# A change to a kernel

A Trainium2 kernel in raw Bass. Each change is traced through the code before it is run; then its result is given, and at the end why.

## The inputs

From the reference program:

~~~python
D_MODEL = 1024
BATCH = 1
SEQ = 512
DEPTH = 2
GRID_W = 64
CTX_LEN = 256
N_EVEN = (DEPTH + 1) // 2
N_ODD = DEPTH // 2
EPS = 1e-6
ML_HEADS = 4
ML_DK = 64
ML_DV = 128
ML_CHUNK = 64
SC_WIDTH = D_MODEL // 2
CONV_K = 3
HYB_SIZES = (ML_HEADS * ML_DK, ML_HEADS * ML_DK, ML_HEADS * ML_DV, ML_HEADS * ML_DV, 4 * ML_HEADS, SC_WIDTH, SC_WIDTH, SC_WIDTH)
HYB_IN = sum(HYB_SIZES)
HYB_OUT = ML_HEADS * ML_DV + SC_WIDTH
ATT_HEADS = 16
KV_HEADS = 4
HEAD_DIM = 64
ATT_IN = (ATT_HEADS + 2 * KV_HEADS) * HEAD_DIM
Q_BLOCK = 128
ROPE_THETA = 10000.0
MLP_HIDDEN = 4 * D_MODEL
D_MIX = D_MODEL
D_POOL = D_MIX // 2
D_SGU = D_MIX // 2
POOL_WINDOWS = (2, 4, 8, 16)
N_POOL_GROUPS = len(POOL_WINDOWS)
POOL_GROUP_DIM = D_POOL // N_POOL_GROUPS
CHUNK = 128
SGU_HEADS = 4
SGU_HEAD_DIM = D_SGU // SGU_HEADS
D_IN = D_POOL + 2 * D_SGU
D_FF = 2816
CONV_WIDTH = 3
N_MOD = 6
DEEPNORM_ALPHA = (2.0 * DEPTH) ** 0.25
DEEPNORM_BETA = (8.0 * DEPTH) ** -0.25
LN_EPS = 1e-5
def setup_inputs(seed=0):
    out = dict(first_inputs(seed))
    for name, value in second_inputs(seed + 1).items():
        if name != "x":
            out[name + "_2"] = value
    return out
def setup_inputs(seed=0):
    import zlib
    import numpy as np
    out = dict(_drawn_inputs(seed))
    spreads = {}
    factors = {'mlstm_norm_g': 4.865, 'q_norm_g': 8.0, 'k_norm_g': 8.0}
    for name, (base, spread) in spreads.items():
        noise = np.random.default_rng([zlib.crc32(name.encode()), seed]).standard_normal(out[name].shape)
        drawn = base * np.exp(spread * noise) if base else spread * noise
        out[name] = __import__('jax').numpy.asarray(drawn.astype(out[name].dtype))
    for name, factor in factors.items():
        out[name] = (out[name] * factor).astype(out[name].dtype)
    return out
~~~

## The kernel

This version passes the check below. Parts that the changes do not touch are left out, as marked.

~~~python
from contextlib import ExitStack
import numpy as np
import concourse.bass as bass
from concourse import mybir
ALU = mybir.AluOpType
ACT = mybir.ActivationFunctionType
AX = mybir.AxisListType
F32 = mybir.dt.float32
F32R = mybir.dt.float32r
P = 128
D = 1024
KD = D // P
NC, NX = 256, 512
NT = NC + NX
TT = NT // P
MH, DK, DV = 4, 64, 128
SCW = 512
HID = 4096
AH, KVH, HD = 16, 4, 64
FF = 2816
SGH = 4
GRID_W = 64
# ... lines 23 to 26 left out
GW = 36
PADW = NT + 4
N_HYB, N_OUT, N_MLP, N_ATT, N_MIX = 25, 8, 64, 12, 12
CH = 8
# ... lines 31 to 51 left out
VEC_AT, VEC_N = dict(_at), _n
C_ID, C_ONE, C_BD, C_ROT, C_MF, C_MB, C_TRI, C_RC = [P * i for i in range(8)]
# ... lines 54 to 72 left out
def wait(eng, sem, at):
    if not isinstance(at, At):
        at = At(at)
    if at.positive():
        eng.wait_ge(sem, at.value())
def build(nc, xin, cvec, wstream, adaw, firstw, vecs_d, consts_d, rope_d, poolw_d, sguw_d, rows_d, out):
    ctx = ExitStack()
    with ctx:
        def sb(name, shape, dt=F32, where=ctx):
            return where.enter_context(nc.sbuf_tensor(name, shape, dt))
        def sem(name):
            return ctx.enter_context(nc.semaphore(name))
        X = sb("X", [P, KD, NT])
# ... lines 86 to 90 left out
        VEC = sb("VEC", [P, VEC_N])
        CON = sb("CON", [P, CON_N])
        Junk = sb("Junk", [P, D])
        MOD = sb("MOD", [P, 2, 2, ADA])
        MRAW = sb("MRAW", [P, 2, 2, ADA])
        GAIN = sb("GAIN", [P, 2, 2, 2, KD])
        OFFS = sb("OFFS", [P, 2, KD])
        LNA = sb("LNA", [P, 4, KD])
# ... lines 99 to 101 left out
        ACOL = sb("ACOL", [P, TT, GW])
        small = sb("small", [P, 56])
        RCOL = small[:, 32:56]
        ident = CON[:, C_ID:C_ID + P]
# ... lines 106 to 112 left out
        HQ = sb("HQ", [P, 2, NT], where=hyb)
        HK = sb("HK", [P, 2, NT], where=hyb)
        p0 = ExitStack()
        FIRST = sb("FIRST", [P, N_FIRST, D], where=p0)
        p0.close()
        HV = sb("HV", [P, TT, MH * DV], where=hyb)
        SO = sb("SO", [P, MH, NT], where=hyb)
        CY = sb("CY", [P, 4, 772], where=hyb)
        RM = sb("RM", [P, NT], where=hyb)
        p1 = ExitStack()
        h0 = [sb("h0_hi", [P, KD, NT], F32R, p1), sb("h0_lo", [P, KD, NT], F32R, p1)]
        rows = [sb(f"rows{i}", [P, NT], where=p1) for i in range(3)]
        p1.close()
        pn = ExitStack()
        NUM = [sb("num_f", [P, MH, NT], where=pn), sb("num_b", [P, MH, NT], where=pn)]
# ... lines 128 to 130 left out
        Mb = sb("Mb", [P, NT], where=p2)
        MD = sb("MD", [P, NT], where=p2)
        DN = sb("DN", [P, NT], where=p2)
        p3 = ExitStack()
        PW = sum(NT - P * i for i in range(TT))
        PB = sb("PB", [P, 2, PW], where=p3)
# ... lines 137 to 144 left out
        att = ExitStack()
        AQ = sb("AQ", [P, 8, NX], where=att)
        AK = sb("AK", [P, 2, NT], where=att)
        AV = sb("AV", [P, TT, KVH * HD], where=att)
        p5 = ExitStack()
        h2 = [sb("h2_hi", [P, KD, NT], F32R, p5), sb("h2_lo", [P, KD, NT], F32R, p5)]
        ROPE = sb("ROPE", [P, 2, NX], where=p5)
        QN = sb("QN", [P, 2, NT], where=p5)
        RT = sb("RT", [P, NX], where=p5)
# ... lines 154 to 161 stand in the diff
        p6.close()
        att.close()
        p7 = ExitStack()
        h3 = [sb("h3_hi", [P, KD, NX], F32R, p7), sb("h3_lo", [P, KD, NX], F32R, p7)]
        hid1 = [sb("hid1_hi", [P, CH, NX], F32R, p7), sb("hid1_lo", [P, CH, NX], F32R, p7)]
        p7.close()
        p8 = ExitStack()
        hs = [sb("hs_hi", [P, KD, NX], F32R, p8), sb("hs_lo", [P, KD, NX], F32R, p8)]
        p9 = ExitStack()
        ms = [sb("ms_hi", [P, KD, NX], F32R, p9), sb("ms_lo", [P, KD, NX], F32R, p9)]
        PAD = 16
        PA = sb("PA", [P, SGH, PAD + NX], where=p9)
        PS = sb("PS", [P, 2, PAD + NX], where=p9)
        PO = sb("PO", [P, NX], where=p9)
        UG = sb("UG", [P, SGH, NX], where=p9)
        VT = sb("VT", [P, 4, NX], where=p9)
        SW = sb("SW", [P, SGH, P], where=p9)
        POW = sb("POW", [P, SGH, P], where=p9)
        ROW = sb("ROW", [P, 3, NX], where=p9)
        p9.close()
        hid2 = [sb("hid2_hi", [P, CH, NX], F32R, p8), sb("hid2_lo", [P, CH, NX], F32R, p8)]
        GP = sb("GP", [P, 2, 2 + NX], where=p8)
        CV = sb("CV", [P, 2, NX], where=p8)
        p8.close()
# ... lines 186 to 191 stand in the diff
        col_sigmoid, col_silu, first_done = map(sem, ("col_sigmoid", "col_silu", "first_done"))
        w_raw = [sem(f"w_raw{i}") for i in range(4)]
        ada_raw = [sem(f"ada_raw{i}") for i in range(2)]
        const_in, c2_in = map(sem, ("const_in", "c2_in"))
        x_in = [sem(f"x_in{i}") for i in range(2)]
        c_in, small_in, late_in, out_dma = map(sem, ("c_in", "small_in", "late_in", "out_dma"))
        w_hi, w_lo, tile_done = map(sem, ("w_hi", "w_lo", "tile_done"))
        tile_free = [sem(f"tile_free{i}") for i in range(2)]
        ada_used, silu_done, silu_ready = map(sem, ("ada_used", "silu_done", "silu_ready"))
        cb_free, mods, vlink = map(sem, ("cb_free", "mods", "vlink"))
        src_ready, hid_ready = map(sem, ("src_ready", "hid_ready"))
        sq_ready, acc_used, std_ready, rstd_ready, nt_ready, nhi_ready = map(
            sem, ("sq_ready", "acc_used", "std_ready", "rstd_ready", "nt_ready", "nhi_ready"))
        col_done, spread_done, var_ready, ln_f_ready = map(sem, ("col_done", "spread_done", "var_ready", "ln_f_ready"))
        gate_step, turned, turn_used = map(sem, ("gate_step", "turned", "turn_used"))
        cu_done, acol_ps, acol_ready = map(sem, ("cu_done", "acol_ps", "acol_ready"))
        m_ps, m_used, md_ready, d_ready, sc_done, p_ready, pv_done, num_used = map(
            sem, ("m_ps", "m_used", "md_ready", "d_ready", "sc_done", "p_ready", "pv_done", "num_used"))
        stab_in, stab_ready, den_read, den_ready, den_spread, den_spread_used, hrstd_ready, chi_ready = map(
            sem, ("stab_in", "stab_ready", "den_read", "den_ready", "den_spread", "den_spread_used", "hrstd_ready",
                  "chi_ready"))
        hsum_ready, hsq_ready, hstat_done, hstd_ready, ht_ready, hhi_ready = map(
            sem, ("hsum_ready", "hsq_ready", "hstat_done", "hstd_ready", "ht_ready", "hhi_ready"))
# ... lines 215 to 223 stand in the diff
            sem, ("v_var", "v_std", "v_normed", "tri_ready", "gated_ps", "gated_ready", "mix_hi"))
        ffconv0, ffconv, ffgelu, ffhi = map(sem, ("ffconv0", "ffconv", "ffgelu", "ffhi"))
        FULL, LAT = (0, NT), (NC, NT)
        def parts(rng):
            return [(0, NC), (NC, NT)] if rng == FULL else [(NC, NT)]
        S_N0, S_MIX, S_N1, S_N2, S_AO, S_N3 = range(6)
        def s_set(l, what):
            return 6 + 3 * l + what
        def freed(eng, t):
# ... lines 233 to 251 left out
        def _(sp):
# ... lines 253 to 255 left out
            for n in range(0, N_FIRST, 3):
                sp.dma_start(FIRST[:, n:n + 3, :], firstw[:, n:n + 3, :]).then_inc(first_in[n // 3], 16)
                if n == 0:
                    sp.dma_start(X[:, 0:4, :], xin[:, 0:4, :]).then_inc(x_in[0], 16)
                if n == 3:
                    sp.dma_start(CON[:, :], consts_d).then_inc(const_in, 16)
                    sp.dma_start(X[:, 4:8, :], xin[:, 4:8, :]).then_inc(x_in[1], 16)
# ... lines 263 to 285 left out
            sp.wait_ge(src_ready, 8 * S_N2 + 1)
            sp.dma_start(ROPE[:, :, :], rope_d).then_inc(late_in, 16)
            stream(T_ATT + 4, T_S)
            for l in range(2):
                t0 = T_S + l * N_S
                stream(t0, t0 + 4)
                sp.wait_ge(src_ready, 8 * s_set(l, 0) + 8)
# ... lines 293 to 296 left out
            for k in range(KD):
                sp.wait_ge(ln_x_ready, 8 * 3 + k + 1)
                sp.dma_start(out[:, k, :], X[:, k, NC:NT]).then_inc(out_dma, 16)
# ... lines 300 to 317 left out
        def _(pe):
# ... lines 319 to 331 left out
            def first_products(t, src, rng, sem, at, kt=KD, between=None):
                lag = 3 if rng == FULL else 4
                for n in range(kt + lag):
                    if between is not None:
                        between(n)
                    for e, k in ((0, n), (1, n - lag)):
# ... lines 338 to 344 left out
                        if e == 0:
                            pe.wait_ge(sem, (at + (k + 1)).value())
# ... lines 347 to 445 left out
            def scores(q, n):
                h, d = q // 2, q % 2
                kb = DK * (h % 2)
# ... lines 449 to 451 left out
                pe.matmul(G[0][:, 512 * (r % 2):512 * (r % 2) + b - a], HK[kb:kb + DK, h // 2, P * i:P * (i + 1)],
                          HQ[kb:kb + DK, h // 2, a:b], start=True, stop=True).then_inc(sc_done, 1)
            def values(q, n):
# ... lines 455 to 462 left out
                pe.matmul(G[1][row:row + 1, NC + a:NC + b], ones[:, 0:1], probs, start=n in (0, 1), stop=n in (2, 7),
                          skip_group_check=True)
# ... lines 465 to 503 left out
            first_products(At(T_HOUT), mixed, FULL, src_ready, At(8 * S_MIX), between=last_head)
# ... lines 505 to 510 left out
            def qk_stats(n, rng):
                pe.wait_ge(qk_sq, n + 1)
                wait(pe, qk_std, n)
                for a, b in parts(rng):
                    last = pe.matmul(ps(B4, a, b), blockones, SQ[:, n % 2, a:b], start=True, stop=True)
                last.then_inc(qk_stat, 1)
            def qk_rotate(n):
# ... lines 518 to 521 left out
                pe.matmul(B6[:, 0:NX], rotate, QN[:, n % 2, NC:NT], start=True, stop=True).then_inc(rot_done, 1)
            for t in range(N_ATT):
                rng = FULL if t < 4 else LAT
                if t == 0:
                    first_products(At(T_ATT), src, FULL, src_ready, At(8 * S_N2))
                elif t > 1:
                    product(At(T_ATT + t), src, rng)
                if 1 <= t < 3:
                    turn(4 + t - 1, 0, TT)
                if t >= 3:
                    qk_stats(t - 3, FULL if t - 3 < 2 else LAT)
                if t >= 4:
                    qk_rotate(t - 4)
# ... lines 535 to 582 stand in the diff
            for m in range(2, KD):
                product(At(T_AOUT + m), src, LAT)
            norm_stats(3, LAT)
            mlp(T_MLP1, h3, hid1, LAT, S_N3, H_M1)
            for l in range(2):
                t0 = T_S + l * N_S
                src = latent(hs)
                def pool_product(g):
                    pe.wait_ge(pooled, 4 * l + g + 1)
# ... lines 592 to 594 left out
                    if g >= 2:
                        pe.wait_ge(src_ready, 8 * s_set(l, 1) + g - 1)
                    pe.matmul(B6[:, 512 * (g % 2):512 * (g % 2) + NX], POW[:, g, :], PO[:, :], start=True,
                              stop=True).then_inc(pool_done, 1)
                def gate_product(h):
# ... lines 600 to 603 left out
                    for c in range(4):
                        last = pe.matmul(B4[:, 512 * (h % 2) + c * P:512 * (h % 2) + (c + 1) * P],
                                         VT[:, c, h * P:(h + 1) * P], SW[:, h, :], start=True, stop=True)
                    last.then_inc(gated_ps, 1)
                for t in range(N_MIX):
                    if t == 0:
                        first_products(At(t0), src, LAT, src_ready, At(8 * s_set(l, 0)))
                    elif t > 1:
                        product(At(t0 + t), src, LAT)
                    if 1 <= t < 5:
# ... lines 614 to 616 left out
                        for i in range(4):
                            last = pe.transpose(B6[:, i * P:(i + 1) * P], T[:, n % 2, i * P:(i + 1) * P], ident)
# ... lines 619 to 627 left out
                first_products(At(t0 + N_MIX), src, LAT, src_ready, At(8 * s_set(l, 1)))
# ... lines 629 to 646 left out
        def _(act):
            def split_hi(t):
                wait(act, w_raw[t % 4], (t // 4 + 1).times(16))
                wait(act, tile_done, t + -1)
                act.activation(Whi[:, t % 2, :], Wraw[:, t % 4, :], ACT.Copy).then_inc(w_hi, 1)
            def evac(t):
                split_hi(t + 2)
            def square(n, k, rng):
# ... lines 655 to 658 left out
                act.activation(dst[:, a:b], X[:, k, a:b], ACT.Square).then_inc(sq_ready, 1)
            def deviation(n, rng):
                c0, c1 = rng[0] // P, rng[1] // P
                act.wait_ge(col_done, n + 1)
                act.activation(RCOL[:, c0:c1], B4[:, c0:c1], ACT.Sqrt, scale=1.0 / D,
                               bias=VEC[:, VEC_AT["eps"]:VEC_AT["eps"] + 1]).then_inc(std_ready, 1)
            def norm(n, rng, par, which):
# ... lines 666 to 668 left out
                for k in range(KD):
                    act.wait_ge(nt_ready, 8 * n + k + 1)
                    for a, b in parts(rng):
                        v = 1 if a == 0 else 0
                        last = act.activation(dst[0][:, k, a - off:b - off], T[:, k % 2, a:b], ACT.Identity,
                                              bias=MOD[:, par, v, which * 24 + k:which * 24 + k + 1])
                    last.then_inc(nhi_ready, 1)
            def mlp(t0, hid, rng, h0_, after):
                a0, b0 = rng
                off = 0 if rng == FULL else NC
                def chunk(i):
                    for j in range(CH):
                        t = At(t0 + j, i, 16)
                        hn = At(h0_ + j, i, CH)
                        evac(t)
                        act.activation(T[:, j % 2, a0:b0], ps(G[t % 2], a0, b0), ACT.Relu).then_inc(
                            tile_free[t % 2], 1)
                        wait(act, hsq2_ready, hn + 1)
                        act.activation(hid[0][:, j, a0 - off:b0 - off], SQ[:, j % 2, a0:b0],
                                       ACT.Copy).then_inc(hidhi_ready, 1)
# ... lines 689 to 718 left out
            for t in range(N_HYB):
                evac(At(t))
                g = ps(G[t % 2], a, b)
                if t == 0:
                    gb = VEC_AT["gate_b"]
                    act.activation(rows[0][0:GW, :], g[0:GW, :], ACT.Identity,
                                   bias=VEC[0:GW, gb:gb + 1]).then_inc(gate_step, 1)
                    act.activation(rows[1][0:GW, :], g[64:64 + GW, :], ACT.Identity,
                                   bias=VEC[64:64 + GW, gb:gb + 1]).then_inc(tile_free[0], 1)
# ... lines 728 to 730 left out
                    act.activation(rows[2][0:GW, :], rows[2][0:GW, :], ACT.Exp, scale=-1.0).then_inc(gate_step, 1)
                    act.wait_ge(gate_step, 3)
                    act.activation(rows[2][0:GW, :], rows[2][0:GW, :], ACT.Ln, bias=1.0).then_inc(gate_step, 1)
                elif t < 3:
                    act.activation(HQ[:, t - 1, :], g, ACT.Copy).then_inc(tile_free[t % 2], 1)
                elif t < 5:
                    act.activation(HK[:, t - 3, :], g, ACT.Copy).then_inc(tile_free[t % 2], 1)
                elif t < 9:
                    n = t - 5
                    wait(act, turned, n - 1)
                    act.activation(T[:, n % 2, 0:NT], g, ACT.Copy).then_inc(tile_free[t % 2], 1)
                elif t < 13:
                    act.activation(SO[:, t - 9, :], g, ACT.Sigmoid).then_inc(tile_free[t % 2], 1)
                elif t < 21 and t % 2 == 1:
                    n = (t - 13) // 2
                    wait(act, cu_done, n - 1)
                    act.activation(SQ[:, n % 2, 0:NT], g, ACT.Copy).then_inc(tile_free[1], 1)
            act.wait_ge(acol_ps, 1)
            act.activation(ACOL[:, :, :], B4[:, 0:TT * GW].rearrange("p (i g) -> p i g", g=GW),
                           ACT.Copy).then_inc(acol_ready, 1)
            act.wait_ge(acol_ready, 1)
            def copy_max(q):
# ... lines 753 to 755 left out
                act.activation(Mb[:, :], ps(B4, 0, NT), ACT.Copy).then_inc(m_used, 1)
            def decays(q):
# ... lines 758 to 760 left out
                for n, (i, a, b, at) in enumerate(pieces(d)):
                    bias = ACOL[:, i, 32 * d + h:32 * d + h + 1]
# ... lines 763 to 777 left out
            def numerator(q):
                act.wait_ge(pv_done, q + 1)
                act.activation(NUM[q % 2][:, q // 2, :], ps(B6, 0, NT), ACT.Copy).then_inc(num_used, 1)
# ... lines 781 to 783 left out
            def head_deviation(h):
                act.wait_ge(hstat_done, h + 1)
                act.activation(RS[:, :], ps(B4, 0, NT), ACT.Sqrt, scale=1.0 / DV,
                               bias=VEC[:, VEC_AT["eps"]:VEC_AT["eps"] + 1]).then_inc(hstd_ready, 1)
            def head_upper(h):
                act.wait_ge(ht_ready, h + 1)
                act.activation(mixa[0][:, h, :], NUM[1][:, h, :], ACT.Copy).then_inc(hhi_ready, 1)
# ... lines 791 to 814 left out
            for j in range(4):
                act.activation(mixb[0][:, j, 0:NC], CY[:, j, 1:1 + NC], ACT.Copy)
                act.activation(mixb[0][:, j, NC:NT], CY[:, j, 3 + NC:3 + NT], ACT.Copy).then_inc(chi_ready, 1)
# ... lines 818 to 838 left out
            for t in range(N_ATT):
                evac(At(T_ATT + t))
                g = G[(T_ATT + t) % 2]
                if t < 2:
                    n = 4 + t
                    wait(act, turned, n - 1)
                    act.activation(T[:, n % 2, 0:NT], ps(g, 0, NT), ACT.Copy).then_inc(
                        tile_free[(T_ATT + t) % 2], 1)
                else:
# ... lines 848 to 852 left out
                    act.activation(T[:, n % 2, a:b], ps(g, a, b), ACT.Copy).then_inc(
# ... lines 854 to 857 left out
                    if n >= 1:
                        a, b = FULL if n - 1 < 2 else LAT
                        act.wait_ge(qk_stat, n)
                        wait(act, qk_n, n - 1)
                        act.activation(RS[:, a:b], ps(B4, a, b), ACT.Sqrt, scale=1.0 / HD,
                                       bias=VEC[:, VEC_AT["eps"]:VEC_AT["eps"] + 1]).then_inc(qk_std, 1)
            act.wait_ge(qk_stat, 10)
            act.wait_ge(qk_n, 9)
# ... lines 866 to 892 stand in the diff
                    freed(act, At(T_AOUT + m - 1))
                    square(3, m - 1, LAT)
            freed(act, At(T_AOUT + KD - 1))
            square(3, KD - 1, LAT)
            norm(3, LAT, 1, 1)
            def enter(k):
                if k == 0:
                    act.wait_ge(mods, 4)
                act.activation(T[:, k % 2, 0:NX], X[:, k, NC:NT], ACT.Identity, scale=GAIN[:, 0, 0, 0, k:k + 1],
                               bias=MOD[:, 0, 0, k:k + 1]).then_inc(ln_f_ready, 1)
                act.activation(hs[0][:, k, :], X[:, k, NC:NT], ACT.Identity, scale=GAIN[:, 0, 0, 0, k:k + 1],
                               bias=MOD[:, 0, 0, k:k + 1]).then_inc(ln_hi_ready, 1)
            mlp(T_MLP1, hid1, LAT, H_M1, enter)
            def layer_norm(n):
                act.wait_ge(var_ready, n + 1)
                act.activation(RCOL[:, 2:6], RCOL[:, 2:6], ACT.Sqrt,
                               bias=VEC[:, VEC_AT["ln_eps"]:VEC_AT["ln_eps"] + 1]).then_inc(std_ready, 1)
                for k in range(KD):
                    act.wait_ge(ln_t_ready, 8 * n + k + 1)
                    if n < 3:
                        scale, bias = GAIN[:, n // 2, 1, n % 2, k:k + 1], OFFS[:, n % 2, k:k + 1]
                        act.activation(hs[0][:, k, :], T[:, k % 2, 0:NX], ACT.Identity, scale=scale,
                                       bias=bias).then_inc(ln_hi_ready, 1)
                        if k >= 2:
                            act.wait_ge(src_ready, 8 * (s_set(n // 2, 2) if n % 2 == 0 else s_set(1, 0)) + k - 1)
                        act.activation(SQ[:, k % 2, 0:NX], T[:, k % 2, 0:NX], ACT.Identity, scale=scale,
                                       bias=bias).then_inc(ln_f_ready, 1)
                    act.activation(X[:, k, NC:NT], T[:, k % 2, 0:NX], ACT.Identity, scale=LNA[:, 0, k:k + 1],
                                   bias=LNA[:, 1, k:k + 1]).then_inc(ln_x_ready, 1)
            for l in range(2):
                t0 = T_S + l * N_S
                def pooled_upper(g):
                    act.wait_ge(pool_done, 4 * l + g + 1)
                    pscale = VEC_AT["pool_scale"] + 4 * l + g
                    act.activation(ms[0][:, g, :], B6[:, 512 * (g % 2):512 * (g % 2) + NX], ACT.Copy,
                                   scale=VEC[:, pscale:pscale + 1]).then_inc(mix_hi, 1)
                for t in range(N_MIX):
                    evac(At(t0 + t))
                    g = ps(G[(t0 + t) % 2], NC, NT)
# ... lines 932 to 938 left out
                    elif t < 8:
                        act.activation(PA[:, t - 4, PAD:PAD + NX], g, ACT.Copy).then_inc(free, 1)
                    else:
                        act.activation(UG[:, t - 8, :], g, ACT.Gelu_apprx_tanh).then_inc(free, 1)
                    if t == 6:
                        act.wait_ge(v_var, l + 1)
                        act.activation(small[:, 24:28], small[:, 16:24].rearrange("p (c s) -> p c s", s=2)[:, :, 1],
                                       ACT.Sqrt, bias=VEC[:, VEC_AT["ln_eps"]:VEC_AT["ln_eps"] + 1]).then_inc(v_std, 1)
# ... lines 947 to 949 left out
                for h in range(SGH):
                    act.wait_ge(gated_ready, 4 * l + h + 1)
                    act.activation(ms[0][:, 4 + h, :], T[:, h % 2, 0:NX], ACT.Copy).then_inc(mix_hi, 1)
# ... lines 953 to 961 left out
                def chunk(i, c0, n_up, last=False):
                    for j in range(n_up):
# ... lines 964 to 966 left out
                        act.activation(GP[:, j % 2, 2:2 + NX], ps(G[t % 2], NC, NT), ACT.Copy).then_inc(
# ... lines 968 to 972 left out
                        act.activation(hid2[0][:, j, :], SQ[:, j % 2, 0:NX], ACT.Copy).then_inc(ffhi, 1)
# ... lines 974 to 987 left out
        def _(dve):
            links = [0]
            def link(ins):
                links[0] += 1
                ins.then_inc(vlink, 1)
                dve.wait_ge(vlink, links[0])
            def split_lo(t):
                wait(dve, w_hi, t + 1)
                dve.tensor_tensor(Wlo[:, t % 2, :], Wraw[:, t % 4, :], Whi[:, t % 2, :].bitcast(F32),
                                  ALU.subtract).then_inc(w_lo, 1)
# ... lines 998 to 1030 left out
            def norm(n, rng, par, which):
# ... lines 1032 to 1035 left out
                dve.reciprocal(RCOL[:, c0:c1], RCOL[:, c0:c1]).then_inc(rstd_ready, 1)
# ... lines 1037 to 1066 left out
            def mlp(t0, hid, rng, h0_, par, ada_layer, ada_par, vectors, before, after):
                a0, b0 = rng
                off = 0 if rng == FULL else NC
                def chunk(i, c0):
# ... lines 1071 to 1077 left out
                    for j in range(CH):
                        t = At(t0 + 16 * c0 + j, i, 16)
                        hn = At(h0_ + CH * c0 + j, i, CH)
# ... lines 1081 to 1189 left out
            def mask_max(q):
# ... lines 1191 to 1193 left out
                dve.tensor_tensor(MD[:, :].rearrange("p (i t) -> p i t", t=P), Mb[:, :].rearrange("p (i t) -> p i t", t=P),
                                  mask.unsqueeze(1).broadcast_to([P, TT, P]), ALU.add).then_inc(md_ready, 1)
# ... lines 1196 to 1209 left out
            def divide(h, d):
# ... lines 1211 to 1213 left out
                dve.tensor_tensor(y, y, ps(B4, 0, NT), ALU.mult).then_inc(den_spread_used, 1)
# ... lines 1215 to 1217 left out
            def invert_std(h, a, b):
                dve.wait_ge(hstd_ready, h + 1)
                dve.reciprocal(RS[:, a:b], RS[:, a:b]).then_inc(hrstd_ready, 1)
# ... lines 1221 to 1225 left out
            def head_lower(h):
                dve.wait_ge(hhi_ready, h + 1)
                dve.tensor_tensor(mixa[1][:, h, :], NUM[1][:, h, :], mixa[0][:, h, :].bitcast(F32),
                                  ALU.subtract).then_inc(src_ready, 1)
            part = NT // 4
# ... lines 1231 to 1261 left out
            for j in range(4):
                dve.wait_ge(chi_ready, j + 1)
                dve.tensor_tensor(mixb[1][:, j, 0:NC], CY[:, j, 1:1 + NC], mixb[0][:, j, 0:NC].bitcast(F32), ALU.subtract)
                dve.tensor_tensor(mixb[1][:, j, NC:NT], CY[:, j, 3 + NC:3 + NT], mixb[0][:, j, NC:NT].bitcast(F32),
                                  ALU.subtract).then_inc(src_ready, 1)
# ... lines 1267 to 1293 left out
            def qk_finish(n):
# ... lines 1295 to 1297 left out
                link(dve.reciprocal(RS[:, a:b], RS[:, a:b]))
# ... lines 1299 to 1306 left out
                if n < 2:
                    dve.tensor_copy(AK[:, n, 0:NC], QN[:, n % 2, 0:NC])
            def qk_turn(n):
                dst = AK[:, n, NC:NT] if n < 2 else AQ[:, n - 2, :]
                link(dve.tensor_tensor(RT[:, :], QN[:, n % 2, NC:NT], ROPE[:, 0, :], ALU.mult))
                dve.wait_ge(rot_done, n + 1)
                link(dve.tensor_tensor(dst, B6[:, 0:NX], ROPE[:, 1, :], ALU.mult))
                dve.tensor_tensor(dst, dst, RT[:, :], ALU.add).then_inc(qk_ready, 1)
            link(dve.tensor_scalar(small[:, 0:1], vec("q_g"), HD ** -0.5, None, ALU.mult))
            for t in range(N_ATT):
                split_lo(At(T_ATT + t + 2))
                if 1 <= t < 3:
                    n = 4 + t - 1
                    dve.wait_ge(turned, n + 1)
                    dve.tensor_copy(AV[:, :, (n - 4) * P:(n - 3) * P],
                                    B6[:, 0:NT].rearrange("p (i c) -> p i c", c=P)).then_inc(turn_used, 1)
                if t == 4:
                    dve.wait_ge(late_in, 16)
                if t >= 3:
                    if t >= 4:
                        qk_turn(t - 4)
                    qk_finish(t - 3)
# ... lines 1329 to 1349 stand in the diff
                    add_squares(3, m - 1, LAT)
            add_squares(3, KD - 1, LAT)
            norm(3, LAT, 1, 1)
            def fold(l):
                add_bias(2 + l, l, 1, 0, ADA)
                link(dve.tensor_scalar(GAIN[:, l, 0, 0, :], MOD[:, l, 0, 8:16], 1.0, None, ALU.add))
                link(dve.tensor_scalar(GAIN[:, l, 0, 1, :], MOD[:, l, 0, 32:40], 1.0, None, ALU.add))
            def fold_norm(n, lng, lnb, ln, nxt, which):
# ... lines 1358 to 1365 left out
            def enter(k):
                dve.wait_ge(ln_f_ready, k + 1)
                dve.wait_ge(ln_hi_ready, k + 1)
                dve.tensor_tensor(hs[1][:, k, :], T[:, k % 2, 0:NX], hs[0][:, k, :].bitcast(F32),
                                  ALU.subtract).then_inc(src_ready, 1)
                dve.tensor_scalar(X[:, k, NC:NT], X[:, k, NC:NT], ALPHA, None, ALU.mult)
# ... lines 1372 to 1381 left out
            def layer_norm(n):
                l = n // 2
                mean, sqs = B4[:, 10:14], B4[:, 2:6]
# ... lines 1385 to 1387 left out
                link(dve.scalar_tensor_tensor(out=RCOL[:, 2:6], in0=sqs, scalar=1.0 / D, in1=RCOL[:, 16:20], op0=ALU.mult,
                                              op1=ALU.subtract))
                dve.tensor_scalar(RCOL[:, 2:6], RCOL[:, 2:6], 0.0, None, ALU.max).then_inc(var_ready, 1)
                dve.wait_ge(std_ready, 4 + n + 1)
                link(dve.reciprocal(RCOL[:, 2:6], RCOL[:, 2:6]))
                dve.tensor_tensor(RCOL[:, 10:14], RCOL[:, 10:14], RCOL[:, 2:6], ALU.mult).then_inc(rstd_ready, 1)
                dve.wait_ge(spread_done, 4 + n + 1)
                def scaled(k):
                    wait(dve, ln_x_ready, 8 * n + k - 1)
                    link(dve.tensor_tensor(T[:, k % 2, 0:NX], X[:, k, NC:NT], ps(B4, NC, NT), ALU.mult))
                    dve.tensor_tensor(T[:, k % 2, 0:NX], T[:, k % 2, 0:NX], ps(B6, NC, NT),
                                      ALU.subtract).then_inc(ln_t_ready, 1)
                scaled(0)
                for k in range(KD):
                    if k + 1 < KD:
                        scaled(k + 1)
                    if n < 3:
                        dve.wait_ge(ln_f_ready, 8 + 8 * n + k + 1)
                        dve.wait_ge(ln_hi_ready, 8 + 8 * n + k + 1)
                        dve.tensor_tensor(hs[1][:, k, :], SQ[:, k % 2, 0:NX], hs[0][:, k, :].bitcast(F32),
                                          ALU.subtract).then_inc(src_ready, 1)
            for l in range(2):
                t0 = T_S + l * N_S
                def pool_tokens(g, w):
# ... lines 1412 to 1423 left out
                    dve.tensor_tensor(PO[:, 0:16], small[:, 0:16], PA[:, g, PAD:PAD + 16], ALU.subtract).then_inc(pooled, 1)
                def pooled_lower(g):
                    dve.wait_ge(mix_hi, 8 * l + g + 1)
                    dve.scalar_tensor_tensor(out=ms[1][:, g, :], in0=B6[:, 512 * (g % 2):512 * (g % 2) + NX],
                                             scalar=vec("pool_scale", 4 * l + g), in1=ms[0][:, g, :].bitcast(F32),
                                             op0=ALU.mult, op1=ALU.subtract).then_inc(src_ready, 1)
                for t in range(N_MIX):
                    split_lo(At(t0 + t + 2))
                    if t == 0:
                        dve.wait_ge(src_ready, 8 * s_set(l, 0) + 8)
# ... lines 1434 to 1439 left out
                    if 1 <= t < 5:
                        n = 4 * l + t - 1
                        dve.wait_ge(v_turned, n + 1)
                        dve.tensor_copy(VT[:, :, (t - 1) * P:t * P],
                                        B6[:, 0:NX].rearrange("p (i c) -> p i c", c=P)).then_inc(v_turn_used, 1)
# ... lines 1445 to 1464 left out
                for h in range(SGH):
                    dve.wait_ge(gated_ps, 4 * l + h + 1)
                    freed(dve, At(t0 + 8 + h))
                    bias = ROW[:, 2, h * P:(h + 1) * P].unsqueeze(1).broadcast_to([P, 4, P])
# ... lines 1469 to 1473 left out
                    dve.tensor_tensor(ms[1][:, 4 + h, :], T[:, h % 2, 0:NX], ms[0][:, 4 + h, :].bitcast(F32),
                                      ALU.subtract).then_inc(src_ready, 1)
# ... lines 1476 to 1486 left out
                def chunk(i, c0, n_up, last=False):
# ... lines 1488 to 1491 left out
                    for j in range(n_up):
# ... lines 1493 to 1502 left out
                        def col(base):
# ... lines 1504 to 1623 left out
def rope():
    half = HD // 2
    inv = np.float32(10000.0) ** (-np.arange(0, half, 2, dtype=np.float32) / np.float32(half))
    t = np.arange(NX)
    row, col = (t // GRID_W).astype(np.float32), (t % GRID_W).astype(np.float32)
# ... lines 1629 to 1650 left out
~~~

## The check

Each version is built for the chip and then run in the instruction-level simulator with its race detector on. The run must end, and the outputs must be finite and agree with the reference within bounds. A version can fail by a data race, a semaphore race, a deadlock, NaN or inf, wrong values, a read of memory that it has not written, or a refusal by the build. The simulator fills memory that was never written with NaN and refuses most reads of bytes that still belong to an earlier tile.

## Change 1, to the kernel above

~~~diff
--- before.py
+++ after.py
@@ -154,8 +154,10 @@
         p5.close()
         p6 = ExitStack()
         ao = [sb("ao_hi", [P, KD, NX], F32R, p6), sb("ao_lo", [P, KD, NX], F32R, p6)]
-        PR = sb("PR", [P, 2, NT], where=p6)
-        PT = sb("PT", [P, 2, TT, NX], where=p6)
+        PR = sb("PR", [P, 4, NT], where=p6)
+        PT = sb("PT", [P, 2, 2 * TT, 2, P], where=p6)
+        RZ = sb("RZ", [P, NX], where=p6)
+        AO = sb("AO", [P, NX], where=p6)
         NM = sb("NM", [P, 64], where=p6)
         ZS = sb("ZS", [P, 64], where=p6)
         ZR = sb("ZR", [P, 64], where=p6)
@@ -186,6 +188,7 @@
         G = [ctx.enter_context(nc.psum_tensor(f"G{i}", [P, 1024], F32)) for i in range(2)]
         B4 = ctx.enter_context(nc.psum_tensor("B4", [P, 1024], F32))
         B6 = ctx.enter_context(nc.psum_tensor("B6", [P, 1024], F32))
+        SB = (G[0], G[1], B4)
         def ps(bank, a, b):
             return bank[:, NC + a:NC + b]
         first_in = [sem(f"first_in{i}") for i in range(N_FIRST // 3)]
@@ -215,9 +218,10 @@
         hsq2_ready, hidhi_ready = map(sem, ("hsq2_ready", "hidhi_ready"))
         qk_sq, qk_stat, qk_std, qk_n, rot_done, qk_ready = map(
             sem, ("qk_sq", "qk_stat", "qk_std", "qk_n", "rot_done", "qk_ready"))
-        as_done, amax_ready, aexp_done, aprob_ready, at_done, at_used, apv_done, ao_hi_ready = map(
-            sem, ("as_done", "amax_ready", "aexp_done", "aprob_ready", "at_done", "at_used", "apv_done",
+        as_done, amax_ready, aexp_done, at_done, at_used_act, at_used_dve, apv_done, ao_hi_ready = map(
+            sem, ("as_done", "amax_ready", "aexp_done", "at_done", "at_used_act", "at_used_dve", "apv_done",
                   "ao_hi_ready"))
+        az_ready, az_done, az_used, apv_used = map(sem, ("az_ready", "az_done", "az_used", "apv_used"))
         ln_hi_ready, ln_x_ready, ln_t_ready = map(sem, ("ln_hi_ready", "ln_x_ready", "ln_t_ready"))
         pooled, pool_done, v_turned, v_turn_used = map(sem, ("pooled", "pool_done", "v_turned", "v_turn_used"))
         v_var, v_std, v_normed, tri_ready, gated_ps, gated_ready, mix_hi = map(
@@ -535,48 +539,73 @@
             qk_stats(9, LAT)
             qk_rotate(8)
             qk_rotate(9)
-            def score(it):
-                j, b, qt = it // 8, it // 2 % 2, 2 * (it // 4 % 2) + it % 2
-                kb = HD * b
-                if it == 0:
+            def scores_of(n):
+                j, qt = n // 4, n % 4
+                if n == 0:
                     pe.wait_ge(qk_ready, 10)
                     pe.wait_ge(tile_free[0], (T_AOUT + 1) // 2)
                     pe.wait_ge(tile_free[1], T_AOUT // 2)
-                wait(pe, aexp_done, it - 1)
-                q = AQ[kb:kb + HD, j, qt * P:(qt + 1) * P]
-                pe.matmul(G[it % 2][:, 0:512], q, AK[kb:kb + HD, j // 4, 0:512], start=True, stop=True)
-                pe.matmul(G[it % 2][:, 512:NT], q, AK[kb:kb + HD, j // 4, 512:NT], start=True,
-                          stop=True).then_inc(as_done, 1)
-            def turn_probs(it):
-                pe.wait_ge(aprob_ready, it + 1)
-                wait(pe, at_used, it)
-                for i in range(TT):
-                    last = pe.transpose(B4[:, i * P:(i + 1) * P], PR[:, it % 2, i * P:(i + 1) * P], ident)
+                wait(pe, aexp_done, 2 * n - 1)
+                for a, b in ((0, 512), (512, NT)):
+                    for e in range(2):
+                        kb = HD * e
+                        last = pe.matmul(SB[(2 * n + e) % 3][:, a:b], AQ[kb:kb + HD, j, qt * P:(qt + 1) * P],
+                                         AK[kb:kb + HD, j // 4, a:b], start=True, stop=True)
+                        if b == NT:
+                            last.then_inc(as_done, 1)
+            def turn_probs(n, part):
+                pe.wait_ge(aexp_done, 2 * n + (1 if part == 0 else 2))
+                if part == 0:
+                    wait(pe, at_used_dve, 2 * n)
+                    wait(pe, az_used, (n - 1) // 4 if n > 4 else 0)
+                elif part == 1:
+                    pe.wait_ge(at_used_act, n + 1)
+                else:
+                    pe.wait_ge(at_used_dve, 2 * n + 1)
+                for u in range(4):
+                    e, i = divmod(4 * part + u, TT)
+                    last = pe.transpose(B6[:, u * P:(u + 1) * P], PR[:, (2 * n + e) % 4, i * P:(i + 1) * P], ident)
                 last.then_inc(at_done, 1)
-            def attend(r, part):
+            def spread_sums(j):
+                pe.wait_ge(az_ready, j + 1)
+                pe.wait_ge(at_used_dve, 2 * min(4 * j + 5, 2 * AH))
+                for qt in range(4):
+                    for e in range(2):
+                        col = 8 * j + 2 * qt + e
+                        last = pe.matmul(B6[HD * e:HD * (e + 1), qt * P:(qt + 1) * P],
+                                         ZR[:, col:col + 1].to_broadcast([P, HD]), ident, start=True, stop=True)
+                last.then_inc(az_done, 1)
+            def attend(r, i):
                 j, half = r // 2, r % 2
-                if part == 0:
-                    pe.wait_ge(at_used, 4 * r + 4)
-                    if half == 0 and j > 1:
-                        pe.wait_ge(src_ready, 8 * S_AO + j - 1)
-                col = 512 * (j % 2) + 2 * P * half
-                for n in range(3 * part, 3 * part + 3):
-                    i, b = n // 2, n % 2
-                    g = 2 * (j // 4) + b
-                    last = pe.matmul(B6[HD * b:HD * (b + 1), col:col + 2 * P], AV[:, i, g * HD:(g + 1) * HD],
-                                     PT[:, r % 2, i, 2 * P * b:2 * P * (b + 1)], start=(i == 0), stop=(i == TT - 1),
-                                     skip_group_check=True)
-                if part == 3:
+                if i == 0:
+                    pe.wait_ge(at_used_dve, 2 * (2 * r + 2))
+                    if half == 0:
+                        wait(pe, apv_used, j)
+                for e in range(2):
+                    g = 2 * (j // 4) + e
+                    last = pe.matmul(B6[HD * e:HD * (e + 1), 512 + 2 * P * half:512 + 2 * P * (half + 1)],
+                                     AV[:, i, g * HD:(g + 1) * HD], PT[:, r % 2, TT * e + i, :, :],
+                                     start=(i == 0), stop=(i == TT - 1), skip_group_check=True)
+                if i == TT - 1:
                     last.then_inc(apv_done, 1)
-            score(0)
-            for it in range(4 * AH):
-                if it + 1 < 4 * AH:
-                    score(it + 1)
-                turn_probs(it)
-                if it >= 4:
-                    attend(it // 4 - 1, it % 4)
-            for part in range(4):
-                attend(AH - 1, part)
+            scores_of(0)
+            for n in range(2 * AH):
+                r, i0 = n // 2 - 1, 3 * (n % 2)
+                if n + 1 < 2 * AH:
+                    scores_of(n + 1)
+                turn_probs(n, 0)
+                if r >= 0:
+                    attend(r, i0)
+                    attend(r, i0 + 1)
+                turn_probs(n, 1)
+                if r >= 0:
+                    attend(r, i0 + 2)
+                turn_probs(n, 2)
+                if n % 4 == 0 and n > 0:
+                    spread_sums(n // 4 - 1)
+            for i in range(TT):
+                attend(AH - 1, i)
+            spread_sums(7)
             pe.wait_ge(aexp_done, 4 * AH)
             src = latent(ao)
             first_products(At(T_AOUT), src, LAT, src_ready, At(8 * S_AO))
@@ -866,27 +895,37 @@
             act.activation(RS[:, NC:NT], ps(B4, NC, NT), ACT.Sqrt, scale=1.0 / HD,
                            bias=VEC[:, VEC_AT["eps"]:VEC_AT["eps"] + 1]).then_inc(qk_std, 1)
             act.wait_ge(qk_ready, 10)
-            for it in range(4 * AH + 1):
-                if it < 4 * AH:
-                    act.wait_ge(amax_ready, it + 1)
-                    wait(act, at_done, it - 1)
-                    act.activation(PR[:, it % 2, :], G[it % 2][:, 0:NT], ACT.Exp, bias=NM[:, it:it + 1],
-                                   accum_out=ZS[:, it:it + 1]).then_inc(aexp_done, 1)
-                if it >= 1:
-                    n = it - 1
-                    hn, qt = n // 4, n % 4
-                    act.wait_ge(at_done, n + 1)
-                    if qt == 0:
-                        wait(act, apv_done, hn - 1)
-                    act.activation(PT[:, hn % 2, :, qt * P:(qt + 1) * P],
-                                   B4[:, 0:NT].rearrange("p (i t) -> p i t", t=P), ACT.Copy).then_inc(at_used, 1)
-                    if n % 8 == 6 and n > 8:
-                        j = n // 8 - 1
-                        act.wait_ge(apv_done, 2 * j + 2)
-                        act.activation(ao[0][:, j, :], B6[:, 512 * (j % 2):512 * (j % 2) + NX],
-                                       ACT.Copy).then_inc(ao_hi_ready, 1)
-            act.wait_ge(apv_done, AH)
-            act.activation(ao[0][:, 7, :], B6[:, 512:1024], ACT.Copy).then_inc(ao_hi_ready, 1)
+            def weigh(e):
+                act.wait_ge(amax_ready, e + 1)
+                if e >= 4:
+                    n = (e - 4) // 2
+                    act.wait_ge(at_done, 3 * n + 2 + e % 2)
+                act.activation(PR[:, e % 4, :], SB[e % 3][:, 0:NT], ACT.Exp, bias=NM[:, e:e + 1],
+                               accum_out=ZS[:, e:e + 1]).then_inc(aexp_done, 1)
+            def keep_sums(j):
+                act.wait_ge(az_done, j + 1)
+                wait(act, apv_used, j)
+                act.activation(RZ[:, :], B6[:, 0:NX], ACT.Copy).then_inc(az_used, 1)
+            def attended_upper(j):
+                act.wait_ge(apv_used, j + 1)
+                act.activation(ao[0][:, j, :], AO[:, :], ACT.Copy).then_inc(ao_hi_ready, 1)
+            weigh(0)
+            weigh(1)
+            for n in range(2 * AH):
+                act.wait_ge(at_done, 3 * n + 1)
+                if n % 2 == 0:
+                    wait(act, apv_done, n // 2 - 1)
+                act.activation(PT[:, n // 2 % 2, 0:4, n % 2, :],
+                               B6[:, 0:NX].rearrange("p (i t) -> p i t", t=P), ACT.Copy).then_inc(at_used_act, 1)
+                if n + 1 < 2 * AH:
+                    weigh(2 * n + 2)
+                    weigh(2 * n + 3)
+                if n % 4 == 0 and n > 0:
+                    keep_sums(n // 4 - 1)
+                if n % 4 == 2 and n > 4:
+                    attended_upper(n // 4 - 1)
+            keep_sums(7)
+            attended_upper(7)
             for m in range(KD):
                 split_hi(At(T_AOUT + m + 2))
                 if m:
@@ -1329,21 +1368,42 @@
             qk_turn(8)
             qk_finish(9)
             qk_turn(9)
-            for it in range(4 * AH):
-                dve.wait_ge(as_done, it + 1)
-                dve.tensor_reduce(NM[:, it:it + 1], G[it % 2][:, 0:NT], AX.X, ALU.max, negate=True).then_inc(amax_ready, 1)
-                dve.wait_ge(aexp_done, it + 1)
-                link(dve.reciprocal(ZR[:, it:it + 1], ZS[:, it:it + 1]))
-                dve.tensor_scalar(PR[:, it % 2, :], PR[:, it % 2, :], ZR[:, it:it + 1], None,
-                                  ALU.mult).then_inc(aprob_ready, 1)
-                if it % 8 == 7 and it > 8:
-                    j = it // 8 - 1
-                    dve.wait_ge(ao_hi_ready, j + 1)
-                    dve.tensor_tensor(ao[1][:, j, :], B6[:, 512 * (j % 2):512 * (j % 2) + NX],
-                                      ao[0][:, j, :].bitcast(F32), ALU.subtract).then_inc(src_ready, 1)
-            dve.wait_ge(ao_hi_ready, 8)
-            dve.tensor_tensor(ao[1][:, 7, :], B6[:, 512:1024], ao[0][:, 7, :].bitcast(F32),
-                              ALU.subtract).then_inc(src_ready, 1)
+            def top(e):
+                dve.wait_ge(as_done, e + 1)
+                dve.tensor_reduce(NM[:, e:e + 1], SB[e % 3][:, 0:NT], AX.X, ALU.max, negate=True).then_inc(amax_ready, 1)
+            def invert_sums(j):
+                dve.wait_ge(aexp_done, 8 * j + 8)
+                dve.reciprocal(ZR[:, 8 * j:8 * j + 8], ZS[:, 8 * j:8 * j + 8]).then_inc(az_ready, 1)
+            def attended(j):
+                dve.wait_ge(apv_done, 2 * j + 2)
+                dve.wait_ge(az_used, j + 1)
+                wait(dve, src_ready, 8 * S_AO + j)
+                wait(dve, ao_hi_ready, j)
+                dve.tensor_tensor(AO[:, :], B6[:, NX:2 * NX], RZ[:, :], ALU.mult).then_inc(apv_used, 1)
+            def attended_lower(j):
+                dve.wait_ge(ao_hi_ready, j + 1)
+                dve.tensor_tensor(ao[1][:, j, :], AO[:, :], ao[0][:, j, :].bitcast(F32),
+                                  ALU.subtract).then_inc(src_ready, 1)
+            top(0)
+            top(1)
+            for n in range(2 * AH):
+                if n + 1 < 2 * AH:
+                    top(2 * n + 2)
+                    top(2 * n + 3)
+                for part in (1, 2):
+                    dve.wait_ge(at_done, 3 * n + part + 1)
+                    if n % 2 == 0:
+                        wait(dve, apv_done, n // 2 - 1)
+                    dve.tensor_copy(PT[:, n // 2 % 2, 4 * part:4 * part + 4, n % 2, :],
+                                    B6[:, 0:NX].rearrange("p (i t) -> p i t", t=P)).then_inc(at_used_dve, 1)
+                if n % 4 == 3:
+                    invert_sums(n // 4)
+                if n % 4 == 1 and n > 4:
+                    attended(n // 4 - 1)
+                if n % 4 == 2 and n > 4:
+                    attended_lower(n // 4 - 1)
+            attended(7)
+            attended_lower(7)
             for m in range(KD):
                 add_residual(At(T_AOUT + m), m, LAT, 1, 2)
                 if m:
~~~

### Trace

1. The hunks in order.
 - p6: PR goes to 4 slots, PT to [P,2,12,2,P], and RZ and AO are new.
 - PSUM: SB = (G0, G1, B4) becomes a score ring of three 2-bank tensors. B6 bank 0 takes transposes and spread sums, bank 1 (cols 512:1024) takes attention sums.
 - Semaphores: `aprob_ready` and `at_used` go; `at_used_act`, `at_used_dve` and four `az_*`/`apv_used` names come.
 - PE: `scores_of`, `turn_probs` in three parts, `spread_sums`, `attend`.
 - ACT: `weigh`, `keep_sums`, `attended_upper`. DVE: `top`, `invert_sums`, `attended`, `attended_lower`.

2. Space. PT stays at 24576 bytes, PR rises 6144 to 12288, and RZ plus AO add 4096. The att scope is 16384+6144+6144 = 28672. p6 is 32768+12288+24576+4096+768 = 74496, so 103168 together. The p8 scope with p9 is 32768+74112 = 106880 and already fits, so on the printed scopes this growth sets no new peak.

3. Does the new overlay meet live bytes? From the att base, PR sits at 61440..73728, over h2_lo, and PT at 73728..98304, over the end of h2_lo, ROPE, QN and RT. `weigh(0)` needs amax, which needs as_done; PE waits `qk_ready, 10` there, after all h2 products and rotations in its in-order stream. RZ and AO, 98304..102400, are later covered by POW and ROW. The printed sync-queue wait before those omitted lines is `src_ready, 8 * s_set(l, 0) + 8`, i.e. 56, long after attention's 40. No live overlap.

4. Score ring. Score e uses SB[e%3], last read by exp e-3. `wait(pe, aexp_done, 2*n-1)`: for n=2, e=4 and 5 need exps 1 and 2 done, count 3, and the wait is 3. For n=31 it is 61, and exp 60 done is what e=63 needs. DVE's `top` precedes each exp through `amax_ready`. B4's old reader, the ACT sqrt, precedes weigh(0) in ACT's FIFO and was consumed before qk_ready 10; e=2 waits for aexp_done 1. The two heads' row tiles write different SB tensors, hence different banks. `as_done` follows e=0 then e=1 in PE completion order, matching `top`'s e+1.

5. PR slots. Probability e reuses slot e%4. For e=4, `at_done` 2 covers parts 0 and 1 of n=0, which read e=0 (divmod gives i 0-3, then 4,5). For e=5, 3 covers part 2. For e=63, n=29 gives 90 = all of n=29. Reads are guarded by aexp_done 2n+1 for part 0 and 2n+2 for the others.

6. B6 bank 0 within one n. Part 0 waits `at_used_dve` 2n, part 1 `at_used_act` n+1, part 2 `at_used_dve` 2n+1. Each writer therefore follows the reader before it. ACT and DVE cannot read bank 0 together, because each new part is transposed only after the last copy.

7. Spread sums. For j=0, at n=4 after part 2: at_used_dve 10 means n=4 fully copied. The next part 0 (n=5) waits az_used (5-1)//4 = 1; n=9 waits 2; n=29 waits 7. For j=7, min(33,32) gives 64, everything copied. Value: out[m,t] = ZR[t,col], with col 8j+2qt+e equal to 2(4j+qt)+e, the column exp wrote into ZS. Heads fall on partitions 64e, as in attend. A stationary operand of step 0 is a plain element step along the partition; the Trainium skill's "SBUF" page says later dims carry only step and count, so it can be encoded. ZR, ident and B6 are fp32.

8. PT. Slot n//2%2 is rewritten at n=4 after `apv_done` 1 (r=0, finished at PE n=3) by both ACT and DVE. Reads in `attend` wait at_used_dve 2(2r+2). Is the ACT part covered? DVE's copy of part 1 needs at_done 3n+2, and PE reached that part after `at_used_act, n + 1`, so it is ordered transitively. Index 4*part+u equals 6e+i, as read. The moving operand [P,2,128] is contiguous, 256 columns against 256 output columns; whether the builder wants equal ranks is not shown, and the element counts agree.

9. Accumulation in bank 1. e=0 and e=1 lie in different quadrants. Does half 1's start damage half 0? Per the skill's "PSUM" page, `first_mm` clears bits, not data, over the bank in the quadrants written; half 0 is complete by then (PE in order, r even before r odd). The next j starts with `wait(pe, apv_used, j)`, after DVE's multiply. `attended(j)` waits apv_done 2j+2, so no PE write overlaps its read. Transposes and spread sums stay in bank 0, a different bank.

10. RZ and AO. RZ is written by ACT after az_done j+1 and apv_used j, and read after az_used j+1. AO is written by DVE and read by ACT after apv_used j+1. DVE's own read in `attended_lower` comes after ao_hi_ready j+1, which follows apv_used j+1, so the same-engine read is covered. The AO rewrite waits `src_ready` 8*S_AO+j and ao_hi_ready j. `invert_sums` waits aexp_done 8j+8, covering ZS. Nothing reads these names before their writers.

11. Can the engines lock? PE n=0: scores_of(1) waits aexp 1, from weigh(0) before ACT's loop; top(0), top(1) precede DVE's loop. At n=5, PE part 0 needs az_used 1: ACT's keep_sums(0) at n=4 needs spread_sums(0), which PE issued at the end of n=4; that needs az_ready 1 (DVE n=3) and at_used_dve 10 (DVE n=4). DVE n=5 `attended(0)` needs apv_done 2, produced after part 1 of PE n=5. PE n=6 attend(2,0) needs apv_used 1 and at_used_dve 12, both from DVE n=5. ACT n=6 upper(0) needs apv_used 1; DVE n=6 lower follows it. No cycle.

12. The tail. attend(15) needs at_used_dve 64. spread_sums(7) needs az_ready 8, from DVE n=31. keep_sums(7) needs az_done 8 and apv_used 7 (DVE n=29); then attended(7), upper(7) and lower(7) follow in order. src_ready rises by 8 in total. PE's `aexp_done, 4 * AH` = 64 still frees G and B4.

13. Semaphores. Each new one is incremented by a single engine in order; splitting the two `at_used` counts keeps thresholds unambiguous. Removed waits on `aprob_ready` have no reader left, because normalisation has moved to RZ. Unnormalised exps are at most 1 with the max subtracted, so sums stay finite and nonzero. The multiply takes one PSUM input, which is legal for DVE.

14. No fault is found. The riskiest access is the spread sums sharing B6 bank 0 with the transposes; `wait(pe, az_used, (n - 1) // 4 if n > 4 else 0)` and the at_used_dve wait close it. What remains is builder acceptance of the broadcast stationary operand and the 3-D moving operand. The forecast is a pass.

Verdict before the run: it passes the check (chance of passing: 84 in 100).

### Result

The version passed the check. It also gave the right result on a Trainium2 chip.

## Why change 1 passed

A near version failed with a data race:

~~~text
RaceCondition: Single-core race (core 0)
WRITE(ao_hi) without proper synchronization with prior op READ(ao_hi) which is DVE instruction #963, but this WRITE is only synchronized with DVE instructions through #962.
Prior Instruction I-14050 : DVE TensorTensor wait:S[ao_hi_ready]>=7 out=[dt.float32r@ao_lo_set+3072:[[4096, 128], [1, 512]]] in=[dt.float32@AO_set:[[512, 128], [1, 512]], dt.float32@ao_hi_set+3072:[[4096, 128], [1, 512]]] op=AluOpType.subtract  update:S[src_ready]++1
[cut]
~~~

From that version to this one:

~~~diff
--- before.py
+++ after.py
@@ -925,5 +925,4 @@
                 if n % 4 == 2 and n > 4:
                     attended_upper(n // 4 - 1)
-            attended_upper(6)
             keep_sums(7)
             attended_upper(7)
~~~

The result depends on each plane of `ao[0]` being written once by ACT before DVE reads it. In the passing version, `if n % 4 == 2 and n > 4:` fires at n = 6, 10, …, 30, so `attended_upper(n // 4 - 1)` covers planes 0 to 6. The tail after the loop is `keep_sums(7)` then `attended_upper(7)`, which is plane 7. Nothing rewrites a plane that `attended_lower` reads.

The near version also had `attended_upper(6)` before `keep_sums(7)`, a second write of plane 6. Its only wait is `act.wait_ge(apv_used, j + 1)`, met at 7 by `attended(6)` at DVE n = 29, while `attended_lower(6)` reads the plane at n = 30. The message names that read: `ao_hi_set+3072` is 6 × 512, with wait `S[ao_hi_ready]>=7`. The write was ordered only through #962, one short of the read #963. Likely #962 is the copy just before it, reached through `at_used_dve` and `at_done`.

The extra call would also have raised `ao_hi_ready` to 8 early, so the wait in `attended_lower(7)` could be met by the wrong increment (not run). The rule that a write must be ordered after a prior read of the same bytes is what the message reports. The chip result for the passing version is stated separately and was right.

The trace in hindsight. No single step decided it; steps 4 to 12 closed the rings and handshakes, and they recount correctly. Step 10 covers AO, RZ and the read of `ao_hi`, and step 12 names only upper(7) in the tail. Neither counts the `attended_upper` calls against the planes (seven in the loop, one after), which is what the near version breaks.

Step 3 is false in "are later covered by POW and ROW": on the printed scopes SW ends at 98688, so it also covers the first 384 bytes of RZ. Its "No live overlap" leans on left-out DMA lines after the wait for 56.

The pass settles the builder's acceptance of the broadcast stationary operand and the 3-D moving operand, left open in steps 8 and 14; the correct chip result covers them there too.

To carry over. When a software-pipelined loop leaves tail calls after it, list which indices the loop already handles and check that each tail call writes a new one. A repeated producer may pass its own wait while the consumer is still reading.
